# A change to a kernel

A Trainium2 kernel in raw Bass. Each change is traced through the code before it is run; then its result is given, and at the end why.

## The inputs

From the reference program:

~~~python
D_MODEL = 1024
BATCH = 1
SEQ = 256
DEPTH = 1
D_FF = 2816
F_GROUPS = 4
F_GROUP_CH = 128
F_WIDTH = F_GROUPS * F_GROUP_CH
DA_HEADS = 4
DA_HEAD_DIM = 64
DA_V_DIM = 2 * DA_HEAD_DIM
QK_WIDTH = DA_HEADS * 2 * DA_HEAD_DIM
V_WIDTH = DA_HEADS * DA_V_DIM
GATE_WIDTH = 2 * D_MODEL
IN_WIDTH = F_WIDTH + 2 * QK_WIDTH + V_WIDTH + GATE_WIDTH
REL_BUCKETS = 32
REL_MAX_DIST = 128
Q_BLOCK = 128
NORM_EPS = 1e-6
SUBLN_EPS = 1e-5
DEPTH_2 = 2
CHUNK = 64
N_A_LAYERS = DEPTH_2 // 2
N_B_LAYERS = DEPTH_2 - N_A_LAYERS
A_WIDTH = 2 * D_MODEL
A_GROUP_LEN = 128
A_HEAD_CH = 128
A_HEADS = A_WIDTH // A_HEAD_CH
B_HEAD_DIM = 64
B_HEADS = D_MODEL // B_HEAD_DIM
B_WIDTH = B_HEADS * B_HEAD_DIM
B_PREV_CHUNKS = 8
B_BAND = (B_PREV_CHUNKS + 1) * CHUNK
B_LEFT_PAD = B_PREV_CHUNKS * CHUNK
REL_CLIP = 256
N_REL = 2 * REL_CLIP + 1
EPS = 1e-6
NEG_INF = -1e30
_drawn_inputs = setup_inputs
def setup_inputs(seed=0):
    out = dict(first_inputs(seed))
    for name, value in second_inputs(seed + 1).items():
        if name != "x":
            out[name + "_2"] = value
    return out
def setup_inputs(seed=0):
    import zlib
    import numpy as np
    out = dict(_drawn_inputs(seed))
    spreads = {}
    factors = {'ffn1_norm': 4.879,
     'mix_norm': 2.947,
     'lambda_k1': 8.0,
     'lambda_q2': 8.0,
     'subln_g': 7.006,
     'ffn2_norm': 6.946,
     'a_norm_g_2': 3.753,
     'a_ln_g_2': 8.0,
     'a_ln_b_2': 8.0,
     'kv_norm_g_2': 8.0,
     'b_norm_g_2': 8.0,
     'final_norm_g_2': 2.843}
    for name, (base, spread) in spreads.items():
        noise = np.random.default_rng([zlib.crc32(name.encode()), seed]).standard_normal(out[name].shape)
        drawn = base * np.exp(spread * noise) if base else spread * noise
        out[name] = __import__('jax').numpy.asarray(drawn.astype(out[name].dtype))
    for name, factor in factors.items():
        out[name] = (out[name] * factor).astype(out[name].dtype)
    return out
~~~

## The kernel

This version passes the check below. Parts that the changes do not touch are left out, as marked.

~~~python
import itertools
from contextlib import ExitStack
import numpy as np
import concourse.bass as bass
from concourse import mybir
from concourse.alu_op_type import AluOpType as ALU
P = 128
TOK = 256
NT = TOK // P
D = 1024
KD = D // P
BC = 256
# ... lines 13 to 57 left out
WIDE = [("ffn1", k, i) for i in WIDE1 for k in ("gate", "up")] + [("ffn1", "gate", NF - 1)]
WIDE += [("mixin", k, 0) for k in ("q", "k", "uf")] + [("mixin", k, 1) for k in ("q", "k", "uf")]
WIDE += [("gates", k, i) for i in range(4) for k in ("ga", "gb")]
WIDE += [("ffn2", k, i) for i in range(1, NF) for k in ("gate", "up")]
WIDE += [("gmlp", k, i) for i in range(0, 7) for k in ("z", "u")] + [("gmlp", "z", 7)]
# ... lines 63 to 69 stand in the diff
RS_COL |= {(what, t): (c + t, 1) for t in range(NT) for what, c in (("first", 104), ("pair", 106))}
# ... lines 71 to 82 stand in the diff
    "x_in10": "x of token tile 1 loaded, its first half", "x_in11": "its second half",
    "first0": "first half of weight block 0 loaded", "first1": "first half of weight block 1 loaded",
    "xf0": "x^T of token tile 0 times the first gain, first half", "xf1": "its second half",
    "xf2": "that of token tile 1, first half", "xf3": "its second half",
    "gc_ps": "first gain by features in a bank", "gc": "and in SBUF", "rb": "powers of the first norm along columns",
    "hi_first": "hi part of the first half of block 1",
    "const_in": "lambda vectors, subln gain and DFT matrices loaded",
    "gain0": "norm gains loaded into GAIN[0]", "gain1": "norm gains loaded into GAIN[1]",
    "ident": "identity (2 steps)", "half": "the exponent -1/2",
    "pair0": "pairs of blocks multiplied for token tile 0", "pair_silu": "first gate of the second layer, tile 0",
# ... lines 93 to 112 left out
    "lam": "VectorE's steps of lambda", "lam_act": "exponentials of lambda",
    "m_q": "Q -> SBUF", "m_v": "V -> SBUF", "m_uf": "Fourier input -> SBUF",
    "m_s": "score banks", "m_add": "bias added", "m_max": "row maxima", "m_neg": "negated maxima",
    "m_exp": "exponentials", "m_rcp": "1 / row sums", "m_c2": "lambda / row sum", "m_t2": "second softmax scaled",
    "m_attn": "attention rows", "m_pT_ps": "attention transposed", "m_pT": "and in SBUF", "m_pv": "attention * V",
    "m_on": "o -> SBUF", "m_sq": "o squared", "m_ssq": "sums of o squared", "m_onn": "o normalised (4 a step)",
    "m_oT": "o transposed", "m_oT_hi": "its hi part", "m_oT_lo": "its lo part",
    "m_t1_ps": "half of the channel DFT", "m_t1a": "token tile 0 of all of it in SBUF (3)", "m_t1b": "token tile 1 (3)",
    "m_ft_ps": "half of the token DFT, cosine and sine part", "m_ft_cos": "all of the cosine part in SBUF (2)",
# ... lines 122 to 127 stand in the diff
    "a_mix": "tokens mixed", "a_zu": "b_s added",
    "b_hb": "relative bias loaded", "b_mask": "chunk mask in it", "b_k": "K -> SBUF", "b_q": "Q -> SBUF",
    "b_v": "V -> SBUF", "b_s": "score banks (4 an iteration)", "b_add": "bias added (3)", "b_max": "row maxima (2)",
    "b_neg": "negated maxima (2)", "b_exp": "exponentials (8)", "b_rcp": "1 / row sums", "b_p": "rows times them (2)",
    "b_pT_ps": "probabilities transposed (3)", "b_pTa": "banks G, U of them in SBUF (2)", "b_pTb": "bank R",
    "b_pv": "(probabilities * V)^T", "b_sz": "silu(z)",
}
def build(nc, T, out):
# ... lines 136 to 138 left out
    with ctx:
# ... lines 140 to 149 left out
        RAW = [sb(f"raw{s}", KD * BC) for s in range(NRAW)]
        HI_ALL, LO_ALL = sb("hi", NHL * KD * BC, f32r), sb("lo", NHL * KD * BC, f32r)
        HI, LO = ([a[:, s * KD * BC:(s + 1) * KD * BC] for s in range(NHL)] for a in (HI_ALL, LO_ALL))
        X = sb("residual", NT * D)
        XN = sb("xn", NT * D)
        xn1 = cursor[0] - 4 * D
        HH_LAST, HL_LAST = at("h_hi_last", 512, f32r, xn1), at("h_lo_last", 512, f32r, xn1 + 2 * KB)
        XT_ALL = sb("xT", 2 * KD * TOK, f32r)
        XT = [XT_ALL[:, c * KD * TOK:(c + 1) * KD * TOK] for c in range(2)]
        GAIN = [sb("gain0", D), sb("gain1", D)]
# ... lines 160 to 163 left out
        IDENT = sb("ident", P)
        ST = sb("stats", 112)
        HALF = sb("minus_half", 4)
        r0 = region(16 * KB)
        XK_ALL = at("xTk", 2 * KD * TOK, f32r, r0)
        XK = [XK_ALL[:, c * KD * TOK:(c + 1) * KD * TOK] for c in range(2)]
# ... lines 170 to 198 left out
        HB = at("bias2", HEADS2 * TOK, f32, a0)
        PTB = at("probsT", 4 * 3 * P, f32, a0 + 16 * KB)
        V2 = [at(f"v2_{b}", 512, f32, a0 + (22 + 2 * b if b < 3 else 36) * KB) for b in range(4)]
        HH2 = [at(f"h_hi_c{b}", 512, f32r, a0 + (28 + 2 * b) * KB) for b in range(2)]
        HL2 = [at(f"h_lo_c{b}", 512, f32r, a0 + (32 + 2 * b) * KB) for b in range(2)]
# ... lines 204 to 210 stand in the diff
        def v3(ap, a):
            return ap.rearrange("p (a c) -> p a c", a=a)
        def fbc(ap, n):
            return ap.unsqueeze(2).broadcast_to([ap.shape[0], ap.shape[1], n])
        def cols_of(w, j):
# ... lines 216 to 218 left out
        w_in, a_in, w_kv, w_qz = T["w_in"][0], T["a_w_in_2"][0], T["w_kv_2"], T["b_w_qz_2"][0]
        COLS = {("ffn1", "gate"): (T["ffn1_wg"][0], 0), ("ffn1", "up"): (T["ffn1_wu"][0], 0),
# ... lines 221 to 228 left out
        def load_block(sp, n):
# ... lines 230 to 235 left out
            if kind == "yab":
                dst = v3(RAW[s][:, :], KD)
                sp.dma_start(dst[:, 0:4, :], cols_of(T["w_fourier_out"][0], i)).then_inc(full[s], 16)
                sp.dma_start(dst[:, 4:8, :], cols_of(T["w_attn_out"][0], i)).then_inc(full[s], 16)
            elif (ph, kind) in ROWS:
                dst = RAW[s][:, :].rearrange("p (r c) -> p r c", r=2)
                sp.dma_start(dst, rows_of(ROWS[ph, kind], i)).then_inc(full[s], 16)
# ... lines 243 to 245 left out
        def load_half(sp, n, half):
            w, j = COLS[BLOCKS[n][:2]]
            rows = slice(4 * half, 4 * half + 4)
            sp.dma_start(v3(RAW[n][:, :], KD)[:, rows, :], cols_of(w, j + BLOCKS[n][2])[:, rows, :]).then_inc(
# ... lines 250 to 264 left out
        def hi(act, n):
            if n < NB:
                act.wait_ge(full[n % NRAW], LANDED[n])
                if n >= NHL:
                    act.wait_ge(S["used"], n - NHL + 1)
                act.activation(HI[n % NHL][:, :], RAW[n % NRAW][:, :], ACT.Copy).then_inc(S["hi"], 1)
        def lo(dve, n):
            if n < NB:
                dve.wait_ge(S["hi"], n + 1)
                dve.tensor_tensor(LO[n % NHL][:, :], RAW[n % NRAW][:, :], HI[n % NHL][:, :].bitcast(f32),
                                  ALU.subtract).then_inc(S["lo"], 1)
# ... lines 276 to 280 left out
        def lo_half(dve, n, half):
# ... lines 282 to 284 left out
            op = dve.tensor_tensor(LO[n % NHL][:, c], RAW[n % NRAW][:, c], HI[n % NHL][:, c].bitcast(f32), ALU.subtract)
            if half:
                op.then_inc(S["lo"], 1)
        def load_x(engine, t, c):
            engine.dma_start(X[:, t * D + c * 512:t * D + (c + 1) * 512],
                             T["x"][0, t * P:(t + 1) * P, c * 512:(c + 1) * 512]).then_inc(S[f"x_in{t}{c}"], 16)
        def load_gain_first(engine):
            engine.dma_start(G8, T[GAINS[0]][0].rearrange("(k p) -> k p", p=P)).then_inc(S["gain0"], 16)
# ... lines 293 to 299 stand in the diff
            wh, wl = v3(HI[n % NHL][:, :], KD), v3(LO[n % NHL][:, :], KD)
            for f in range(2):
                o = (other if f and other else bank)[:, f * TOK:(f + 1) * TOK]
                if f and other_free:
                    pe.wait_ge(*other_free)
                for k in range(nk):
                    if half_way and f == 0 and k == nk // 2:
                        pe.wait_ge(S["xt_lo"], half_way)
# ... lines 308 to 315 left out
        def wide_to_features(pe, b, banks, free, x=None):
# ... lines 317 to 331 left out
            of_lo(banks[0], slice(0, P), False).then_inc(S["wide"], 1)
            pe.wait_ge(*free[1])
            of_lo(banks[1], slice(P, 2 * P), True)
            of_hi(banks[1], slice(P, 2 * P), False).then_inc(S["used"], 1)
        def summed(b, f):
            return S["wide_sum"], 2 * NTHW[b] + f + 1
        def to_tokens(pe, n, bank, x, tiles=range(NT), half_way=0, ks=range(KD)):
            wh, wl = v3(HI[n % NHL][:, :], KD), v3(LO[n % NHL][:, :], KD)
            for t in tiles:
                o = bank[:, t * BC:(t + 1) * BC]
                for k in ks:
                    if half_way and k == KD // 2:
                        pe.wait_ge(S["xt_lo"], half_way)
# ... lines 345 to 349 left out
        def pair_to_tokens(pe, n, bank, x, t, half_way=0, ks=range(KD)):
# ... lines 351 to 353 left out
            for k in ks:
                if half_way and k == KD // 2:
                    pe.wait_ge(S["xt_lo"], half_way)
# ... lines 357 to 395 left out
        def contract_last(pe, ph, q=None):
            a, b = COUNT[ph] - 2, COUNT[ph] - 1
            contract_ready(pe, ph, a)
            contract_part(pe, ph, a, 0)
            contract_ready(pe, ph, b)
            contract_part(pe, ph, b, 0, (0,)).then_inc(S["acc_end"], 1)
# ... lines 402 to 412 stand in the diff
                b = 2 * t + half
                pe.wait_ge(S["xn"], rows_done(g, t, half))
                for k in range(4):
                    c = t * D + (4 * half + k) * P
                    end = pe.transpose(xt_bank(q, b)[:, k * P:(k + 1) * P], XN[:, c:c + P], IDENT[:, :])
                end.then_inc(S["xt_ps"], 1)
        def busy(pe, n):
            for _ in range(n):
                pe.matmul(ACC[2][:, 0:P], IDENT[:, :], IDENT[:, :], start=True, stop=True)
# ... lines 422 to 426 left out
        def x_transposes(pe, t, half):
# ... lines 428 to 432 left out
            end.then_inc(S["xt_ps"], 1)
        def power_row(pe, t):
            c = RS_COL["norm", 0, t][0]
            pe.wait_ge(S["rsqrt"], RS_ORDER.index(("norm", 0, t)) + 1)
            pe.transpose(RB[t], ST[:, c:c + 1].broadcast_to([P, P]), IDENT[:, :]).then_inc(S["rb"], 1)
        def pe_start(pe):
# ... lines 439 to 441 left out
            pe.transpose(ACC[1][:, 0:KD], G8, IDENT[0:KD, 0:KD]).then_inc(S["gc_ps"], 1)
# ... lines 443 to 462 left out
            pe.wait_ge(S["xt_lo"], 3)
            to_tokens(pe, 1, U, XT, (1,), half_way=4).then_inc(S["used"], 1)
# ... lines 465 to 476 left out
        def pe_ffn(pe, ph, q, after=None):
            for i in range(NF):
# ... lines 479 to 486 left out
                if i == 0:
                    pe.wait_ge(S["silu"], H0[ph])
                    pe.wait_ge(S["xt_lo"], 4 * q + 1)
# ... lines 490 to 492 left out
                    pair_to_tokens(pe, n, G, XT, 0, ks=range(6, KD)).then_inc(S["pair0"], 1)
                    pe.wait_ge(S["xt_lo"], 4 * q + 3)
                    pair_to_tokens(pe, n, U, XT, 1, half_way=4 * q + 4).then_inc(S["used"], 2)
                else:
                    if ph == "ffn1":
                        if i == NF - 1:
                            wide_to_features(pe, (ph, "gate", i), (G, U), [summed((ph, "up", i - 1), f) for f in range(2)])
                        else:
                            pe.wait_ge(S["silu"], H0[ph] + i)
                            to_features(pe, n, G, XT).then_inc(S["used"], 1)
# ... lines 503 to 519 left out
                    if ph == "ffn1" and i == NF - 1:
                        to_features(pe, n + 1, G, XT, other=U, other_free=summed((ph, "gate", i), 1)).then_inc(S["used"], 1)
                    elif ph == "ffn1":
                        to_features(pe, n + 1, U, XT).then_inc(S["used"], 1)
# ... lines 524 to 606 left out
        def pe_mixin(pe):
            n = NTH["mixin", "v", 0]
            pe.wait_ge(S["lo"], n + 1)
            pe.wait_ge(S["xt_lo"], 4 + 1)
# ... lines 611 to 613 left out
            pair_to_tokens(pe, n, M, XT, 0, ks=range(6, KD)).then_inc(S["pair0"], 1)
            pe.wait_ge(S["xt_lo"], 4 + 3)
            pair_to_tokens(pe, n, ACC[1], XT, 1, half_way=4 + 4).then_inc(S["used"], 2)
# ... lines 617 to 637 left out
        def pe_gates(pe):
            def wide(kind, i, free):
                pe.wait_ge(S["lo"], NTH["gates", kind, i] + 1)
                wide_to_features(pe, ("gates", kind, i), GATE_BANKS[kind, i], free)
            def sums(kind, i):
                return [summed(("gates", kind, i), f) for f in range(2)]
            def branches(i, banks, free, other=None):
# ... lines 645 to 648 left out
                to_features(pe, n, banks[0], FT, 0, 4).then_inc(S["yab_f"], 1)
# ... lines 650 to 652 left out
                if other:
                    to_features(pe, n, banks[1], OT, 4, 4, other=other, first_half="g_half").then_inc(S["used"], 1)
                else:
                    to_features(pe, n, banks[1], OT, 4, 4).then_inc(S["used"], 1)
# ... lines 657 to 682 left out
        def one_to_tokens(pe, n, bank, place, t, ks=range(KD)):
# ... lines 684 to 691 left out
        def pe_gmlp(pe):
            n = NTH["vgate", "v", 0]
            pe.wait_ge(S["lo"], n + 2)
            pe.wait_ge(S["xt_lo"], 12 + 1)
            pair_to_tokens(pe, n, ACC[0], XT, 0, half_way=12 + 2).then_inc(S["pair0"], 1)
            pe.wait_ge(S["lo"], n + 3)
            pe.wait_ge(S["res"], 12)
# ... lines 699 to 702 left out
            pe.wait_ge(S["xt_lo"], 12 + 3)
            pair_to_tokens(pe, n, ACC[2], XT, 1, half_way=12 + 4).then_inc(S["used"], 2)
            pe.wait_ge(S["lo"], n + 4)
            one_to_tokens(pe, n + 3, ACC[1], 1, 0).then_inc(S["pair0"], 1)
            pair_to_tokens(pe, n + 2, ACC[3], XT, 1).then_inc(S["used"], 2)
            for m in (2, 3):
                pe.wait_ge(S["lo"], n + 2 * m + 2)
                pe.wait_ge(S["a_v"], 2 * (m - 2) + 1)
                pair_to_tokens(pe, n + 2 * m, VGB[m % 2][0], XT, 0).then_inc(S["pair0"], 1)
                pe.wait_ge(S["a_v"], 2 * (m - 2) + 2)
                pair_to_tokens(pe, n + 2 * m, VGB[m % 2][1], XT, 1).then_inc(S["used"], 2)
# ... lines 714 to 738 left out
            for i in range(2, 8):
# ... lines 740 to 750 left out
                else:
# ... lines 752 to 755 left out
                    to_features(pe, NTH[u], U, XT, other=G, first_half="u_half").then_inc(S["used"], 1)
            contract_last(pe, "gmlp", 4)
        PT_ORDER = [(U, G, R)] * 4
        WK = ((G, U), (ACC[1], ACC[2]), (ACC[2], ACC[3]), (ACC[0], ACC[1]))
# ... lines 760 to 782 left out
        def b_pT(pe, i):
            for bank in PT_ORDER[i]:
                pe.wait_ge(S["b_p"], 2 * i + 1 + (bank is R))
# ... lines 786 to 808 left out
                                skip_group_check=True)
            end.then_inc(S["b_pv"], 1)
        def pe_chunk(pe):
            n = NTH["chunk", "v", 0]
            pe.wait_ge(S["lo"], n + 1)
# ... lines 814 to 831 stand in the diff
            wide(("chunk", "k", 1), WK[1], ((S["b_v"], 2), summed(("chunk", "q", 0), 0)), XK_ALL)
            wide(("chunk", "q", 1), WQ[1], (summed(("chunk", "q", 0), 1), summed(("chunk", "z", 0), 1)))
            b_pT(pe, 0)
            pe.wait_ge(S["lo"], n + 9)
            pair_to_tokens(pe, n + 7, M, XK, 0).then_inc(S["pair0"], 1)
            pe.wait_ge(*summed(("chunk", "k", 1), 0))
            pair_to_tokens(pe, n + 7, ACC[1], XK, 1).then_inc(S["used"], 2)
# ... lines 839 to 870 left out
        def half_row(t, c):
            return slice(t * D + c * 512, t * D + (c + 1) * 512)
        def square(act, g, t, c):
            act.activation(SA[:, :] if (t, c) == (1, 0) else XN[:, half_row(t, c)], X[:, half_row(t, c)], ACT.Square,
                           scale=D ** -0.5,
                           accum_out=ST[:, 4 * g + 2 * t + c:4 * g + 2 * t + c + 1]).then_inc(S["ssq"], 1)
        def variance(dve, g, t):
            dve.wait_ge(S["ssq"], squares_done(g, t))
            c = RS_COL["norm", g, t][0]
# ... lines 880 to 882 left out
        def power(pool, what):
            c, w = RS_COL[what]
            pool.wait_ge(S["var"], RS_ORDER.index(what) + 1)
            pool.tensor_tensor(ST[:, c:c + w], ST[:, c:c + w], HALF[:, 0:w], ALU.pow).then_inc(S["rsqrt"], 1)
        def power_first(pool, t):
# ... lines 888 to 895 stand in the diff
            for n in range(2):
                dve.scalar_tensor_tensor(out=dst[:, half_row(t, n)], in0=X[:, half_row(t, n)], scalar=ST[:, c:c + 1],
                                         in1=GAIN[g % 2][:, n * 512:(n + 1) * 512], op0=ALU.mult,
                                         op1=ALU.mult).then_inc(S["xn"], 1)
        def add_acc(dve, t, c, scale):
            dve.scalar_tensor_tensor(out=X[:, half_row(t, c)], in0=ACC[2 * t + c][:, :], scalar=scale,
                                     in1=X[:, half_row(t, c)], op0=ALU.mult, op1=ALU.add).then_inc(S["res"], 1)
        def xt_dst(x, b):
            t, half = b // 2, b % 2
            return v3(x[:, :], KD)[:, 4 * half:4 * half + 4, t * P:(t + 1) * P]
        def xt_hi(act, q, x, b):
            act.wait_ge(S["xt_ps"], 4 * q + b + 1)
            act.activation(xt_dst(x[0], b), v3(xt_bank(q, b)[:, :], 4), ACT.Copy).then_inc(S["xt_hi"], 1)
        def xt_lo(dve, q, x, b):
# ... lines 910 to 915 stand in the diff
            dve.wait_ge(S["xt_ps"], b + 1)
            dve.tensor_tensor(xf(b), v3(XBANK[b][:, :], 4), fbc(GC[:, 4 * (b % 2):4 * (b % 2) + 4], P),
                              ALU.mult).then_inc(S[f"xf{b}"], 1)
        def normed(b):
            return v3(XTN[:, b * 512:(b + 1) * 512], 4)
        def norm_first(dve, b):
            dve.wait_ge(S["rb"], b // 2 + 1)
            dve.wait_ge(S[f"xf{b}"], 1)
            dve.tensor_tensor(normed(b), xf(b), RB[b // 2].unsqueeze(1).broadcast_to([P, 4, P]), ALU.mult).then_inc(S["xn"], 1)
        def xt_hi_first(act, b):
            act.wait_ge(S["xn"], b + 1)
            act.activation(xt_dst(XT[0], b), normed(b), ACT.Copy).then_inc(S["xt_hi"], 1)
        def xt_lo_first(dve, b):
            dve.wait_ge(S["xt_hi"], b + 1)
            dve.tensor_tensor(xt_dst(XT[1], b), normed(b), xt_dst(XT[0], b).bitcast(f32), ALU.subtract).then_inc(S["xt_lo"], 1)
        def h_hi(act, ph, i):
# ... lines 932 to 936 left out
            if ph in ("ffn1", "ffn2") and i == 0:
                act.wait_ge(S["hT"], 1 if ph == "ffn1" else 2)
                act.activation(HH[:, :], M[:, :], ACT.Copy).then_inc(S["hh"], 1)
# ... lines 940 to 943 left out
            act.activation(h_parts(ph, i)[0][:, :], H[:, :], ACT.Copy).then_inc(S["hh"], 1)
        LAST = D + 512
        def act_end(act):
            act.wait_ge(S["gain1"], 16 * 4)
            for c, bank in enumerate((G, U)):
                act.activation(bank[:, :], GAIN[1][:, c * 512:(c + 1) * 512], ACT.Copy).then_inc(S["end_gain"], 1)
            for t, c in ((0, 0), (0, 1), (1, 0)):
                act.wait_ge(S["res"], 16 + 2 * t + c + 1)
                square(act, 7, t, c)
            for n, k in enumerate((31, 108)):
                act.wait_ge(S["res"], 19 + n + 1)
                cols = slice(LAST + n * BC, LAST + (n + 1) * BC)
                act.activation(XN[:, cols], X[:, cols], ACT.Square, scale=D ** -0.5,
                               accum_out=ST[:, k:k + 1]).then_inc(S["ssq"], 1)
            k = RS_COL["norm", 7, 1][0]
            act.wait_ge(S["rsqrt"], RS_ORDER.index(("norm", 7, 1)) + 1)
            act.wait_ge(S["end_xg"], 1)
            o = XN[:, half_row(1, 0)]
# ... lines 962 to 969 stand in the diff
                    square(act, g, t, c)
                hi(act, n + 2 + t)
                xt_hi(act, q, x, 2 * t)
                xt_hi(act, q, x, 2 * t + 1)
        def wide_act(act, b, banks, dst, f, scale=1.0):
            if f:
                act.wait_ge(S["used"], NTH[b] + 1)
            else:
                act.wait_ge(S["wide"], NTHW[b] + 1)
            act.activation(dst[:, f * TOK:(f + 1) * TOK], banks[f][:, TOK:512], ACT.Copy,
                           scale=scale).then_inc(S["wide_r"], 1)
        def act_ffn2(act):
# ... lines 982 to 998 left out
            for half, (h, count, hh) in enumerate((("f_h", 1, "f_hh"), ("h", H0["ffn2"] + NF, "hh"))):
                c = slice(half * TOK, (half + 1) * TOK)
                act.wait_ge(S[h], count)
                act.activation(HH_LAST[:, c], H[:, c], ACT.Copy).then_inc(S[hh], 1)
# ... lines 1003 to 1020 left out
        def act_ffn(act, ph):
            for i in range(NF if ph == "ffn1" else 1):
# ... lines 1023 to 1043 left out
                else:
# ... lines 1045 to 1047 left out
                    else:
                        for t in range(NT):
                            c = slice(t * BC, (t + 1) * BC)
                            k = RS_COL["norm", 0, t][0]
                            act.activation(SA[:, c], G[:, c], ACT.Silu, scale=ST[:, k:k + 1]).then_inc(S[("silu_first", "silu")[t]], 1)
# ... lines 1053 to 1074 left out
        def t1_act(act, n):
            act.wait_ge(S["m_t1_ps"], n)
            for bank, dst, sem in ((M, SA, "m_t1a"), (R, SB, "m_t1b")):
                half = bank[:, 0:4 * NCH].rearrange("p (g c k) -> p g c k", g=2, c=2)
                full = dst[:, :].rearrange("p (g c k) -> p g c k", g=2, c=2)
                act.activation(full[:, :, :, 0:NCH], half, ACT.Copy).then_inc(S[sem], 1)
                for c, sign in enumerate((1.0, -1.0)):
                    act.activation(full[:, :, c, NCH:P], half[:, :, c, 63:0:-1], ACT.Copy, scale=sign).then_inc(S[sem], 1)
        def m_pT_act(act, j):
# ... lines 1084 to 1086 left out
            act.activation(PT1[0][:, :], ACC[0][:, :], ACT.Copy).then_inc(S["m_pT"], 1)
            act.wait_ge(S["m_pT_ps"], 2 * j + 2)
            act.activation(PT1[1][:, :], ACC[1][:, :], ACT.Copy).then_inc(S["m_pT"], 1)
# ... lines 1090 to 1093 left out
        def ft_cos_act(act, j):
# ... lines 1095 to 1099 left out
            act.activation(y[:, :, 0:NCOS], cos, ACT.Copy).then_inc(S["m_ft_cos"], 1)
            act.activation(y[:, :, NCOS:TOK], cos_back, ACT.Copy).then_inc(S["m_ft_cos"], 1)
        def ft_hi_act(act, j):
            act.wait_ge(S["m_ft"], 2 * j + 2)
            act.activation(FT[0][:, 2 * j * TOK:2 * (j + 1) * TOK], FTS[:, :], ACT.Copy).then_inc(S["m_ft_hi"], 1)
        def oT_act(act, j):
            act.wait_ge(S["m_oT"], j + 1)
            act.activation(OT[0][:, 2 * j * TOK:2 * (j + 1) * TOK], OTB[j][:, :], ACT.Copy).then_inc(S["m_oT_hi"], 1)
        def m_v_act(act, t):
# ... lines 1109 to 1112 left out
            act.activation(V1[t][:, :], (M, ACC[1])[t][:, :], ACT.Copy).then_inc(S["m_v"], 1)
# ... lines 1114 to 1148 left out
        def act_gates(act):
# ... lines 1150 to 1199 left out
            for half, (h, hh) in enumerate((("g_h", "g_hh"), ("h", "hh"))):
                c = slice(half * TOK, (half + 1) * TOK)
                act.wait_ge(S[h], H0["gates"] + 4 if half else 1)
                act.activation(HH_LAST[:, c], H[:, c], ACT.Copy).then_inc(S[hh], 1)
# ... lines 1204 to 1209 left out
        def act_pair(act, n):
# ... lines 1211 to 1216 left out
            def square_x(m, t, c):
                act.wait_ge(S["res"], 8 + 2 * t + c + 1)
# ... lines 1219 to 1235 left out
        def act_gmlp(act):
# ... lines 1237 to 1296 left out
            act.activation(HH_LAST[:, 0:TOK], H[:, 0:TOK], ACT.Copy).then_inc(S["last_hh"], 1)
# ... lines 1298 to 1300 left out
            act.activation(HH_LAST[:, TOK:512], H[:, TOK:512], ACT.Copy).then_inc(S["hh"], 1)
        def act_chunk(act):
            n = NTH["chunk", "v", 0]
            def v(i):
# ... lines 1305 to 1308 left out
                act.activation(V2[i][:, :], (M, ACC[1])[i % 2][:, :], ACT.Copy).then_inc(S["b_v"], 1)
# ... lines 1310 to 1337 left out
            def p_t(i):
                if i:
                    act.wait_ge(S["b_pv"], i)
                for bank in PT_ORDER[i]:
                    if bank is not R:
                        two = slice(2, 4) if bank is U else slice(0, 2)
                        act.wait_ge(S["b_pT_ps"], pt_count(i, bank))
                        act.activation(v3(PTB[:, :], 4)[:, two, P:3 * P], v3(bank[:, :], 2),
                                       ACT.Copy).then_inc(S["b_pTa"], 1)
# ... lines 1347 to 1354 stand in the diff
            wide_q(0)
            hi(act, n + 7)
            wide_z(0)
            warm(act, ACT.Exp)
            hi(act, n + 8)
# ... lines 1360 to 1402 left out
            p_t(3)
            h_hi(act, "chunk", 3)
        def h_lo(dve, ph, i):
            dve.wait_ge(S["hh"], H0[ph] + i + 1)
            a, b = h_parts(ph, i)
# ... lines 1408 to 1431 stand in the diff
        def dve_end(dve):
            for c in range(2):
                dve.wait_ge(S["acc_end"], 12 + c + 1)
                add_acc(dve, 0, c, 1.0)
            variance(dve, 7, 0)
            k = RS_COL["norm", 7, 0][0]
            dve.wait_ge(S["rsqrt"], RS_ORDER.index(("norm", 7, 0)) + 1)
            for c in range(2):
                dve.wait_ge(S["end_gain"], c + 1)
                dve.scalar_tensor_tensor(out=XN[:, half_row(0, c)], in0=(G, U)[c][:, :], scalar=ST[:, k:k + 1],
                                         in1=X[:, half_row(0, c)], op0=ALU.mult, op1=ALU.mult).then_inc(S["xn"], 1)
# ... lines 1443 to 1447 left out
            dve.wait_ge(S["res"], 16 + 4)
            o = X[:, LAST + BC:LAST + 2 * BC]
            dve.scalar_tensor_tensor(out=o, in0=R[:, 0:BC], scalar=1.0, in1=o, op0=ALU.mult, op1=ALU.add).then_inc(S["res"], 1)
# ... lines 1451 to 1456 left out
            dve.wait_ge(S["rsqrt"], RS_ORDER.index(("norm", 7, 1)) + 1)
            dve.wait_ge(S["end_gain"], 2)
            for q in range(2):
                cols = slice(LAST + q * BC, LAST + (q + 1) * BC)
                dve.scalar_tensor_tensor(out=XN[:, cols], in0=U[:, q * BC:(q + 1) * BC], scalar=ST[:, k:k + 1],
                                         in1=X[:, cols], op0=ALU.mult, op1=ALU.mult).then_inc(S["end_q"], 1)
        def bias_prepare(dve):
# ... lines 1464 to 1487 left out
            dve.tensor_tensor(v3(rises[:, 0:n * h4], n), v3(low[:, 0:n * h4], n)[:, ::-1, :],
                              v3(low[:, h4:], n)[:, ::-1, :], ALU.subtract).then_inc(S["bias_rel"], 1)
            dve.tensor_tensor(rises[:, n * h4:(n + 1) * h4], RBI[:, 17 * h4:18 * h4], RBI[:, 0:h4],
                              ALU.subtract).then_inc(S["bias_rel"], 1)
            dve.tensor_tensor(rises[:, (n + 1) * h4:NSTEP * h4], RBI[:, 18 * h4:32 * h4], RBI[:, 17 * h4:31 * h4],
                              ALU.subtract).then_inc(S["bias_rel"], 1)
# ... lines 1494 to 1508 left out
        def bias_sign(act, s):
# ... lines 1510 to 1518 left out
            if s == 0:
                act.activation(B1_OF[:, :, 3, :], v3(SGN[0][:, :], NT), ACT.Identity, bias=BASE[:, 3:4],
                               scale=rise).then_inc(S["bias_prod"], 1)
            else:
                if s > 2:
                    act.wait_ge(S["bias_acc"], s - 2)
                act.activation(PROD[s % 2], SGN[s % 4][:, :], ACT.Copy, scale=rise).then_inc(S["bias_prod"], 1)
        def bias_out(act):
            act.wait_ge(S["bias_dve"], 3 * NSTEP)
            for h, bank in enumerate((M, R)):
                act.activation(B1_OF[:, :, h, :], v3(bank[:, :], NT), ACT.Copy).then_inc(S["bias_out"], 1)
# ... lines 1530 to 1547 left out
        def lambda_dve(dve):
# ... lines 1549 to 1557 left out
            dve.tensor_tensor(ST[:, LAM + 4:LAM + 5], ST[:, LAM + 3:LAM + 4], ST[:, LAM + 2:LAM + 3],
                              ALU.subtract).then_inc(S["lam"], 1)
# ... lines 1560 to 1563 left out
        def wide_dve(dve, b, banks, dst, f):
            dve.wait_ge(S["wide_r"], 2 * NTHW[b] + f + 1)
            o = dst[:, f * TOK:(f + 1) * TOK]
            dve.tensor_tensor(o, banks[f][:, 0:TOK], o, ALU.add).then_inc(S["wide_sum"], 1)
# ... lines 1568 to 1572 left out
        def dve_ffn2(dve):
            def h_last(up):
# ... lines 1575 to 1583 left out
                dve.tensor_tensor(HL_LAST[:, first], H[:, first], HH_LAST[:, first].bitcast(f32),
                                  ALU.subtract).then_inc(S["f_hl"], 1)
                dve.wait_ge(S["hh"], H0["ffn2"] + NF)
                dve.tensor_tensor(HL_LAST[:, second], H[:, second], HH_LAST[:, second].bitcast(f32),
                                  ALU.subtract).then_inc(S["hl"], 1)
# ... lines 1589 to 1781 left out
        def dve_gates(dve):
# ... lines 1783 to 1794 left out
            def gated_last():
# ... lines 1796 to 1814 left out
                dve.tensor_tensor(HL_LAST[:, second], H[:, second], HH_LAST[:, second].bitcast(f32),
                                  ALU.subtract).then_inc(S["hl"], 1)
            def wide(kind, i, dst):
                for f in range(2):
                    wide_dve(dve, ("gates", kind, i), GATE_BANKS[kind, i], dst, f)
# ... lines 1820 to 1852 left out
        def dve_pair(dve, n):
            def times_gain(t, c):
                dve.wait_ge(S["res"], 8 + 2 * t + c + 1)
                dve.wait_ge(S["gain1"], 16 * 2)
                dve.tensor_tensor(XN[:, half_row(t, c)], X[:, half_row(t, c)], GAIN[1][:, c * 512:(c + 1) * 512],
                                  ALU.mult).then_inc(S["a_xg"], 1)
            def variances(t):
# ... lines 1860 to 1863 left out
                dve.wait_ge(S["var"], RS_ORDER.index(("first", t)) + 1)
# ... lines 1865 to 1870 left out
            def both_norms(t):
                dve.wait_ge(S["rsqrt"], RS_ORDER.index(("pair", t)) + 1)
                dve.wait_ge(S["gain0"], 16 * 3)
                for c in range(2):
                    o = XN[:, half_row(t, c)]
                    dve.scalar_tensor_tensor(out=o, in0=o, scalar=ST[:, 106 + t:107 + t],
                                             in1=GAIN[0][:, c * 512:(c + 1) * 512], op0=ALU.mult,
                                             op1=ALU.mult).then_inc(S["xn"], 1)
# ... lines 1879 to 1905 left out
            for t in range(NT):
                dve.wait_ge(S["rsqrt"], RS_ORDER.index(("first", t)) + 1)
                for c in range(2):
                    o = X[:, half_row(t, c)]
                    dve.scalar_tensor_tensor(out=o, in0=o, scalar=ST[:, 104 + t:105 + t],
                                             in1=GAIN[1][:, c * 512:(c + 1) * 512], op0=ALU.mult,
                                             op1=ALU.mult).then_inc(S["xn"], 1)
        def dve_gmlp(dve):
# ... lines 1914 to 1918 left out
            def v_ln(i):
# ... lines 1920 to 1927 left out
                if i == 0:
                    dve.wait_ge(S["rsqrt"], RS_ORDER.index(("ln",)) + 1)
# ... lines 1930 to 1949 left out
            def gated_last():
# ... lines 1951 to 1955 left out
                dve.tensor_tensor(HL_LAST[:, 0:TOK], H[:, 0:TOK], HH_LAST[:, 0:TOK].bitcast(f32),
                                  ALU.subtract).then_inc(S["last_hl"], 1)
# ... lines 1958 to 1960 left out
                dve.tensor_tensor(HL_LAST[:, TOK:512], H[:, TOK:512], HH_LAST[:, TOK:512].bitcast(f32),
                                  ALU.subtract).then_inc(S["hl"], 1)
# ... lines 1963 to 2023 left out
        def b_softmax(dve, i):
# ... lines 2025 to 2032 left out
            dve.tensor_reduce(ST[:, 80:84], v3(XN[:, 0:D], 4), AX.X, ALU.max).then_inc(S["b_max"], 1)
# ... lines 2034 to 2039 left out
            dve.tensor_reduce(ST[:, 84:88], v3(XN[:, D:1536], 4), AX.X, ALU.max).then_inc(S["b_max"], 1)
# ... lines 2041 to 2053 left out
        def b_h(dve, i):
            dve.wait_ge(S["b_pv"], i + 1)
            dve.wait_ge(S["b_sz"], i + 1)
            dve.wait_ge(S["hl"], H0["chunk"] + i)
            dve.tensor_tensor(H[:, :], M[:, :], SA[:, :], ALU.mult).then_inc(S["h"], 1)
# ... lines 2059 to 2070 stand in the diff
            def k(i):
                for f in range(2):
                    wide_dve(dve, ("chunk", "k", i), WK[i], KT2, f)
            def q(i):
                for f in range(2):
# ... lines 2076 to 2134 left out
        def load_ln_params(pool, i):
            pool.dma_start(APAR[i % 2][:, :], T["a_par"][i, :].partition_broadcast(P)).then_inc(S[f"a_par{i % 2}"], 16)
        def load_w_s(pool):
            pool.wait_ge(S["lo"], NTH["ffn2", "gate", 2] + 1)
            pool.dma_start(WT[:, :], T["a_ws_t"]).then_inc(S["a_ws"], 16)
# ... lines 2140 to 2142 left out
        def store(engine, t, c):
            rows_out = out[0].rearrange("(t p) (n c) -> t n p c", p=P, n=2)
            engine.dma_start(rows_out[t, c], XN[:, half_row(t, c)]).then_inc(S["out_done"], 16)
        def store_quarter(engine, q):
            rows_out = out[0].rearrange("(t p) (n c) -> t n p c", p=P, n=4)
            engine.dma_start(rows_out[1, 2 + q], XN[:, LAST + q * BC:LAST + (q + 1) * BC]).then_inc(S["out_done"], 16)
        block = ctx.enter_context(nc.Block())
        @block.sync
        def _(sp):
# ... lines 2152 to 2168 left out
            for n in range(LEAD + 1, NB):
                b = BLOCKS[n - LEAD]
                if b == ("ffn1", "gate", 3):
                    load_gain(sp, 1)
                    for m, name in enumerate(("lambda_q1", "lambda_k1", "lambda_q2", "lambda_k2")):
                        sp.dma_start(LQ[:, m * DH:(m + 1) * DH], T[name][0].partition_broadcast(P)).then_inc(S["const_in"], 16)
                    sp.dma_start(SUBG[:, :], T["subln_g"][0].partition_broadcast(P)).then_inc(S["const_in"], 16)
                    sp.dma_start(CC[:, :], T["dft_ch"]).then_inc(S["const_in"], 16)
                    sp.dma_start(v3(CS[:, :], NT), T["dft_tok"]).then_inc(S["const_in"], 16)
                elif b == ("gates", "ga", 0):
                    load_gain(sp, 2)
                elif b == ("ffn2", "gate", 0):
                    load_gain(sp, 3)
# ... lines 2182 to 2189 stand in the diff
            store(sp, 0, 0)
            sp.wait_ge(S["xn"], rows_done(7, 0, 1))
            store(sp, 0, 1)
            for q in range(2):
                sp.wait_ge(S["end_q"], q + 1)
# ... lines 2195 to 2197 left out
        def _(pool):
            pool.memset(IDENT[:, :], 0.0).then_inc(S["ident"], 1)
# ... lines 2200 to 2213 left out
            pool.wait_ge(S["res"], 12)
# ... lines 2215 to 2222 left out
            pool.wait_ge(S["res"], 16)
# ... lines 2224 to 2226 left out
            pool.wait_ge(S["res"], 16 + 3)
            pool.wait_ge(S["gain1"], 16 * 4)
            pool.tensor_tensor(XN[:, half_row(1, 0)], X[:, half_row(1, 0)], GAIN[1][:, 0:512], ALU.mult).then_inc(S["end_xg"], 1)
# ... lines 2230 to 2300 left out
def kernel(**inputs):
    import concourse.bacc as bacc
    from concourse.bass_utils import run_bass_kernel_spmd
    arrays = {name: np.ascontiguousarray(a) for name, a in inputs.items()}
    ch, tk = np.arange(P), np.arange(TOK)
    ang_c = 2 * np.pi * (np.outer(ch, ch) % P) / P
    ang_t = 2 * np.pi * (np.outer(tk, tk) % TOK) / TOK
    cos, sin = np.cos(ang_c)[:, :NCH], np.sin(ang_c)[:, :NCH]
    arrays["dft_ch"] = (np.concatenate([cos, sin], 1) / np.sqrt(P * TOK)).astype(np.float32)
    dft = np.concatenate([np.cos(ang_t)[:, :NCOS], -np.sin(ang_t)[:, 1:NSIN + 1]], 1).reshape(NT, P, TOK)
    arrays["dft_tok"] = np.ascontiguousarray(dft.transpose(1, 0, 2)).astype(np.float32)
    arrays["steps"] = 0.5 - np.array(STEPS, np.float32)
# ... lines 2313 to 2318 stand in the diff
    out = nc.dram_tensor("out", (1, TOK, D), mybir.dt.float32, kind="ExternalOutput").ap()
    build(nc, T, out)
    r = run_bass_kernel_spmd(nc, [{"in_" + name: a for name, a in arrays.items()}], core_ids=[0])
    return r.results[0]["out"]
~~~

## The check

Each version is built for the chip and then run in the instruction-level simulator with its race detector on. The run must end, and the outputs must be finite and agree with the reference within bounds. A version can fail by a data race, a semaphore race, a deadlock, NaN or inf, wrong values, a read of memory that it has not written, or a refusal by the build. The simulator fills memory that was never written with NaN and refuses most reads of bytes that still belong to an earlier tile.

## Change 1, to the kernel above

~~~diff
--- before.py
+++ after.py
@@ -63,7 +63,7 @@
 WIDE += [b for b in BLOCKS if b[0] == "chunk" and b[1] in ("k", "q", "z")]
 NTHW = {b: n for n, b in enumerate(WIDE)}
 UNITS = [(0, 0), (0, 1), (1, 0), (1, 1), (2, 0), (2, 1), (4, 0), (4, 1), (3, 0), (3, 1),
-         (5, 0), (5, 1), (6, 0), (6, 1), (7, 0), (7, 1)]
+         (5, 0), (5, 1), (7, 0), (7, 1)]
 RS_COL = {("norm", g, t): (32 + 2 * g + t, 1) for g in (0, 1) for t in range(NT)}
 RS_COL |= {("head", 0): (74, 4), ("head", 1): (74, 4)}
 RS_COL |= {("norm", 2, t): (36 + t, 1) for t in range(NT)}
@@ -71,12 +71,11 @@
 RS_COL |= {("ln",): (72, 2)}
 RS_COL |= {("norm", g, t): (32 + 2 * g + t, 1) for g in (5, 7) for t in range(NT)}
 RS_ORDER = list(RS_COL)
-GAINS = ["ffn1_norm", "mix_norm", "ffn2_norm", "final_norm", "a_norm_g_2", "kv_norm_g_2", "b_norm_g_2",
-         "final_norm_g_2"]
+GAINS = ["ffn1_norm", "mix_norm", "ffn2_norm", "final_norm", "a_norm_g_2", None, None, "final_norm_g_2"]
 def rows_done(g, t, half=1):
     return 2 * UNITS.index((g, t)) + half + 1
 def squares_done(g, t):
-    return 2 * [u for u in UNITS if u[0] != 6].index((g, t)) + 2
+    return 2 * UNITS.index((g, t)) + 2
 SEMS = {
     "hi": "hi parts of weight blocks", "lo": "lo parts of weight blocks", "used": "weight blocks multiplied",
     "x_in00": "x of token tile 0 loaded, its first half", "x_in01": "its second half",
@@ -122,6 +121,7 @@
     "m_ft": "sine part added (2)", "m_ft_hi": "hi part of the DFT", "m_ft_lo": "its lo part",
     "a_xg": "half rows of X times the final norm's gain", "a_pair": "steps of the two norms' variances",
     "a_v": "v after gelu", "a_bn": "its statistics by 256", "a_mv": "its mean and variance (a token tile each)",
+    "xk_hi": "hi parts of x^T times the two vectors of the chunked attention (2 x 2 token tiles x 3 banks)",
     "a_mu": "its negated mean",
     "a_par0": "LayerNorm parameters loaded, even blocks", "a_par1": "odd blocks", "a_ws": "W_s^T of all heads loaded",
     "a_zero": "its masked part", "a_vg": "(v - mean) * gain (2 tiles)", "a_vs": "v after LayerNorm (2 tiles)",
@@ -204,7 +204,7 @@
         KT2, QT2 = SB, GAIN[0][:, 0:512]
         G, U, M, R = [ctx.enter_context(nc.psum_tensor(n, [P, 512], f32)) for n in ("pG", "pU", "pM", "pR")]
         ACC = [ctx.enter_context(nc.psum_tensor(f"pAcc{i}", [P, 512], f32)) for i in range(4)]
-        XBANK, XBANK_M, XBANK_B = (G, U, M, R), (G, U, R, ACC[0]), (ACC[2], ACC[3], R, ACC[0])
+        XBANK, XBANK_M = (G, U, M, R), (G, U, R, ACC[0])
         RB = (ACC[0][:, 0:P], ACC[3][:, 0:P])
         S = {n: ctx.enter_context(nc.semaphore("s_" + n)) for n in SEMS}
         full = [ctx.enter_context(nc.semaphore(f"s_full{s}")) for s in range(NRAW)]
@@ -293,7 +293,9 @@
         def load_gain(sp, n):
             w = T[GAINS[n]]
             w = w if len(w.shape) == 1 else w[0]
-            if n > 1:
+            if n == 7:
+                sp.wait_ge(S["xt_lo"], 24)
+            elif n > 1:
                 sp.wait_ge(S["xn"], rows_done(n - 2, 1))
             sp.dma_start(GAIN[n % 2][:, :], w.partition_broadcast(P)).then_inc(S[f"gain{n % 2}"], 16)
         def to_features(pe, n, bank, x, k0=0, nk=KD, half_way=0, other=None, first_half=None, other_free=None):
@@ -402,11 +404,25 @@
             contract_part(pe, ph, b, 0, (1,)).then_inc(S["acc_end"], 1)
             contract_part(pe, ph, a, 1).then_inc(S["used"], 1)
             contract_part(pe, ph, b, 1, (0,)).then_inc(S["acc_end"], 1)
-            if q is not None:
+            if q == 4:
+                transposes_k(pe, 0)
+            elif q is not None:
                 transposes(pe, q, 0)
             contract_part(pe, ph, b, 1, (1,)).then_inc(S["used"], 1)
         def xt_bank(q, b):
-            return (XBANK_B if q == 5 else XBANK_M if q in (1, 4) else XBANK)[b]
+            return (XBANK_M if q == 1 else XBANK)[b]
+        XK_BANK = ((G, U, R), (ACC[0], ACC[2], ACC[3]))
+        XK_PART = (range(0, 2), range(2, 4), range(4, KD))
+        def transposes_k(pe, t):
+            for j, ks in enumerate(XK_PART):
+                pe.wait_ge(S["xn"], rows_done(5, t, j // 2))
+                for k in ks:
+                    end = pe.transpose(xk_bank(t, k), XN[:, t * D + k * P:t * D + (k + 1) * P], IDENT[:, :])
+                end.then_inc(S["xt_ps"], 1)
+        def xk_bank(t, k):
+            j = min(k // 2, 2)
+            place = k - XK_PART[j][0]
+            return XK_BANK[t][j][:, place * P:(place + 1) * P]
         def transposes(pe, q, t):
             g = q if q < 3 else q + 1
             for half in range(2):
@@ -814,18 +830,16 @@
             pe.wait_ge(S["xt_lo"], 16 + 1)
             pe.wait_ge(S["lo"], n + 2)
             pair_to_tokens(pe, n, M, XK, 0, half_way=16 + 2, ks=range(0, 6))
-            transposes(pe, 4, 1)
+            transposes_k(pe, 1)
             pair_to_tokens(pe, n, M, XK, 0, ks=range(6, KD)).then_inc(S["pair0"], 1)
             pe.wait_ge(S["xt_lo"], 16 + 3)
             pair_to_tokens(pe, n, ACC[1], XK, 1, half_way=16 + 4).then_inc(S["used"], 2)
-            transposes(pe, 5, 0)
-            transposes(pe, 5, 1)
             def wide(b, banks, free, x=None):
                 pe.wait_ge(S["lo"], NTH[b] + 1)
                 wide_to_features(pe, b, banks, free, x)
             def sums(kind, i):
                 return [summed(("chunk", kind, i), f) for f in range(2)]
-            wide(("chunk", "k", 0), WK[0], [(S["xt_lo"], 16 + 4)] * 2, XK_ALL)
+            wide(("chunk", "k", 0), WK[0], [(S["xt_lo"], 20 + 1)] * 2, XK_ALL)
             wide(("chunk", "q", 0), WQ[0], [(S["xt_lo"], 24)] * 2)
             wide(("chunk", "z", 0), WZ[0], ((S["b_v"], 1), (S["xt_lo"], 24)))
             b_scores(pe, 0)
@@ -888,8 +902,8 @@
             pool.wait_ge(S["var"], RS_ORDER.index(("first", t)) + 1)
             pool.tensor_tensor(ST[:, 104 + t:105 + t], ST[:, 38 + 2 * t:39 + 2 * t], HALF[:, 0:1],
                                ALU.pow).then_inc(S["rsqrt"], 1)
-        def rows(dve, g, t, dst, rstd_of=None):
-            what = ("norm", g if rstd_of is None else rstd_of, t)
+        def rows(dve, g, t, dst):
+            what = ("norm", g, t)
             c = RS_COL[what][0]
             dve.wait_ge(S["rsqrt"], RS_ORDER.index(what) + 1)
             dve.wait_ge(S[f"gain{g % 2}"], 16 * (g // 2 + 1))
@@ -910,6 +924,34 @@
             dve.wait_ge(S["xt_hi"], 4 * q + b + 1)
             dve.tensor_tensor(xt_dst(x[1], b), v3(xt_bank(q, b)[:, :], 4), xt_dst(x[0], b).bitcast(f32),
                               ALU.subtract).then_inc(S["xt_lo"], 1)
+        CG = GAIN[1][:, 0:2 * KD]
+        def gain_of(norm, k):
+            return CG[:, KD * norm + k:KD * norm + k + 1]
+        def xk_to(x, t, k):
+            return v3(x[:, :], KD)[:, k, t * P:(t + 1) * P]
+        def xk_hi(act, norm, t, j):
+            act.wait_ge(S["xt_ps"], 16 + 3 * t + j + 1)
+            act.wait_ge(S["gain1"], 16 * 3)
+            if norm:
+                act.wait_ge(S["xt_lo"], 16 + 2 * t + j // 2 + 1)
+            for k in XK_PART[j]:
+                end = act.activation(xk_to((XT if norm else XK)[0], t, k), xk_bank(t, k), ACT.Copy, scale=gain_of(norm, k))
+            end.then_inc(S["xk_hi"], 1)
+        def xk_lo(dve, norm, t, j):
+            x = XT if norm else XK
+            dve.wait_ge(S["xk_hi"], 6 * norm + 3 * t + j + 1)
+            for k in XK_PART[j]:
+                end = dve.scalar_tensor_tensor(out=xk_to(x[1], t, k), in0=xk_bank(t, k), scalar=gain_of(norm, k),
+                                               in1=xk_to(x[0], t, k).bitcast(f32), op0=ALU.mult, op1=ALU.subtract)
+            if j:
+                end.then_inc(S["xt_lo"], 1)
+        def rows_plain(dve, g, t):
+            what = ("norm", g, t)
+            c = RS_COL[what][0]
+            dve.wait_ge(S["rsqrt"], RS_ORDER.index(what) + 1)
+            for n in range(2):
+                dve.tensor_scalar(XN[:, half_row(t, n)], X[:, half_row(t, n)], ST[:, c:c + 1], None,
+                                  ALU.mult).then_inc(S["xn"], 1)
         def xf(b):
             return v3(XTF[:, b * 512:(b + 1) * 512], 4)
         def xt_first(dve, b):
@@ -962,8 +1004,25 @@
             act.activation(o, o, ACT.Copy, scale=ST[:, k:k + 1]).then_inc(S["end_row"], 1)
             act.wait_ge(S["end_row"], 1)
             store(act, 1, 0)
+        def act_turn_twice(act, r, g, n):
+            for t in range(NT):
+                for c in range(2):
+                    act.wait_ge(S["res"], 4 * r + 2 * t + c + 1)
+                    square(act, g, t, c)
+                if t:
+                    hi(act, n + 2)
+                for j in range(3):
+                    xk_hi(act, 0, t, j)
+            for j in range(3):
+                xk_hi(act, 1, 0, j)
+            hi(act, n + 3)
+            for j in range(3):
+                xk_hi(act, 1, 1, j)
         def act_turn(act, r, g, q, x, n):
             hi(act, n + 1)
+            if q == 4:
+                act_turn_twice(act, r, g, n)
+                return
             for t in range(NT):
                 for c in range(2):
                     act.wait_ge(S["res"], 4 * r + 2 * t + c + 1)
@@ -1347,8 +1406,6 @@
             v(0)
             hi(act, n + 4)
             v(1)
-            for b in range(4):
-                xt_hi(act, 5, XT, b)
             hi(act, n + 5)
             wide_k(0)
             hi(act, n + 6)
@@ -1408,24 +1465,34 @@
             src = M if ph in ("ffn1", "ffn2") and i == 0 else H
             dve.tensor_tensor(b[:, :], src[:, :], a[:, :].bitcast(f32), ALU.subtract).then_inc(S["hl"], 1)
         def dve_turn(dve, r, g, q, ph, scale, x, n):
+            def x_rows(t):
+                if q == 4:
+                    rows_plain(dve, g, t)
+                else:
+                    rows(dve, g, t, XN)
+            def x_lo(t):
+                if q == 4:
+                    for j in range(3):
+                        xk_lo(dve, 0, t, j)
+                else:
+                    xt_lo(dve, q, x, 2 * t)
+                    xt_lo(dve, q, x, 2 * t + 1)
             lo_half(dve, n + 1, 0)
             for c in range(2):
                 dve.wait_ge(S["acc_end"], 3 * r + c + 1)
                 add_acc(dve, 0, c, scale)
             lo_half(dve, n + 1, 1)
             variance(dve, g, 0)
-            rows(dve, g, 0, XN)
+            x_rows(0)
             dve.wait_ge(S["acc_end"], 3 * r + 3)
             add_acc(dve, 1, 0, scale)
-            xt_lo(dve, q, x, 0)
-            xt_lo(dve, q, x, 1)
+            x_lo(0)
             dve.wait_ge(S["used"], NTH[ph, CONTRACT[ph], COUNT[ph] - 1] + 1)
             add_acc(dve, 1, 1, scale)
             variance(dve, g, 1)
-            rows(dve, g, 1, XN)
+            x_rows(1)
             lo_half(dve, n + 2, 0)
-            xt_lo(dve, q, x, 2)
-            xt_lo(dve, q, x, 3)
+            x_lo(1)
             lo_half(dve, n + 2, 1)
             if r < 3:
                 lo(dve, n + 3)
@@ -2059,12 +2126,11 @@
         def dve_chunk(dve):
             n = NTH["chunk", "v", 0]
             dve_turn(dve, 3, 5, 4, "gmlp", 1.0, XK, n)
-            for t in range(NT):
-                dve.wait_ge(S["xt_ps"], 16 + 2 * t + 2)
-                rows(dve, 6, t, XN, rstd_of=5)
+            for j in range(3):
+                xk_lo(dve, 1, 0, j)
             lo(dve, n + 3)
-            for b in range(4):
-                xt_lo(dve, 5, XT, b)
+            for j in range(3):
+                xk_lo(dve, 1, 1, j)
             lo(dve, n + 4)
             dve.wait_ge(S["b_hb"], 16)
             dve.memset(v3(HB[:, :], HEADS2)[0:CHUNK, :, 0:CHUNK], NEG).then_inc(S["b_mask"], 1)
@@ -2182,8 +2248,8 @@
                 elif b == ("ffn2", "gate", 1):
                     load_gain(sp, 4)
                 elif b == ("gmlp", "z", 0):
-                    load_gain(sp, 5)
-                    load_gain(sp, 6)
+                    sp.wait_ge(S["xn"], rows_done(3, 1))
+                    sp.dma_start(CG, T["chunk_gains"]).then_inc(S["gain1"], 16)
                 load_block(sp, n)
             load_gain(sp, 7)
             sp.wait_ge(S["xn"], rows_done(7, 0, 0))
@@ -2313,6 +2379,8 @@
     parts = [arrays.pop(name).reshape(AW // BC, BC) for name in ("a_ln_g_2", "a_ln_b_2", "a_b_s_2")]
     arrays["a_par"] = np.concatenate(parts, axis=1)
     arrays["a_ws_t"] = np.ascontiguousarray(arrays.pop("a_w_s_2")[0].transpose(2, 0, 1)).reshape(P, HEADS2 * P)
+    gains = [arrays.pop(name).reshape(KD, P) for name in ("kv_norm_g_2", "b_norm_g_2")]
+    arrays["chunk_gains"] = np.ascontiguousarray(np.concatenate(gains).T)
     nc = bacc.Bacc("TRN2", target_bir_lowering=False, num_devices=1)
     T = {name: nc.dram_tensor("in_" + name, a.shape, mybir.dt.from_np(a.dtype), kind="ExternalInput").ap()
          for name, a in arrays.items()}
~~~

### Trace

1. Hunks in order.
- `WIDE`/`UNITS`: unit 6 dropped, so `rows_done(7,...)` moves down by 4; `squares_done` keeps its values.
- `GAINS` 5 and 6 become None; new semaphore `xk_hi`; `XBANK_B` removed.
- `load_gain`: n == 7 waits on `xt_lo` 24.
- `contract_last`, `transposes_k`, `xk_bank`: q = 4 transposes go to `XK_BANK` = (G, U, R), (ACC[0], ACC[2], ACC[3]), three `xt_ps` increments a tile.
- `pe_chunk`: `transposes_k(pe, 1)`; q = 5 transposes removed; the wait before `WK[0]` becomes `xt_lo` 21.
- `rows` loses `rstd_of`; new `CG`, `xk_hi`, `xk_lo`, `rows_plain`.
- `act_turn_twice`; `xt_hi(act, 5, ...)` removed; `dve_turn`, `dve_chunk` use `xk_lo`.
- SP: one DMA into `CG` = `GAIN[1][:, 0:16]` on `gain1` replaces two gain loads; host builds `chunk_gains`, shape (128, 16).

2. `xn` counts. Unit (5,0) has index 10: `rows_done(5,0,0)` = 21, `(5,0,1)` = 22, tile 1 gives 23, 24; unit 7 gives 25 to 28. `rows_plain` increments twice a tile, as `rows` did. `transposes_k` uses j // 2 = 0, 0, 1; k = 0..3 lie in the first 512 columns, k = 4..7 in the second. The counts agree.

3. `xt_ps`: 16 before q = 4, then 17, 18, 19 for tile 0 and 20, 21, 22 for tile 1. `xk_hi` waits `16 + 3 * t + j + 1`, the same numbers. `xk_hi` semaphore: ACT order (0,0,j) = 1..3, (0,1,j) = 4..6, (1,0,j) = 7..9, (1,1,j) = 10..12; `6 * norm + 3 * t + j + 1` matches. `xt_lo` increments only for j = 1, 2: 17, 18 (XK tile 0), 19, 20 (XK tile 1), 21, 22 (XT tile 0), 23, 24 (XT tile 1). PE's waits 17, 18, 19, 20, 24 keep their meaning. `gain1`: loads 1, 3, `CG`, 7 give 16, 32, 48, 64, so `16 * 3` and `16 * 4` hold; the `CG` DMA waits `rows_done(3, 1)` as load 5 did, and load 7 waits `xt_lo` 24, after the last reader of `CG`.

4. Values. `chunk_gains[p, 8 * norm + k]` is gain `norm` at feature 128k + p, and `gain_of(norm, k)` is that column, a per-partition scalar for a transposed block. `xk_lo` forms bank × gain − hi. Each operation has one PSUM tensor input and an fp32 pointer scalar in SBUF; no rule is broken. `xk_bank`: k = 4..7 give places 0..3, 512 columns, one bank.

5. Deadlock? ACT's `hi(act, n + 2)` now comes after the squares of tile 1; DVE needs it in `lo_half(dve, n + 2, 0)`, after `x_rows(1)`, which needs only those squares. Its `used` wait depends on NHL, which is left out. `xk_hi(act, 0, 1, j)` needs `xt_ps` 20, which PE gives after `xt_lo` 18 and `xn` 23; neither needs later ACT work. DVE's `xk_lo(dve, 1, 0, j)` needs `xk_hi` 7..9, which need `xt_lo` 17, 18. `lo(dve, n + 3)` follows `hi(act, n + 3)`, which follows (1,0,2). No cycle shows.

6. ACT against DVE on one bank. The Trainium skill, PSUM — Partial Sum Buffer, states that a ScalarE read and a VectorE read of one bank collide even at disjoint columns, which is why k is split by bank. First pass: DVE reads bank j after `xk_hi` count j; ACT is then on bank j + 1. Second pass: ACT rereads G, U after `xt_lo` 17, R after 18, ACC[0], ACC[2] after 19, ACC[3] after 20, all after DVE's first reads. DVE's second reads wait on `xk_hi` 7..12. These pairs are ordered.

7. PE's transposes into the banks. Tile 0 goes to G, U, R; before, it used G and U only. R's earlier readers in `gmlp` are left out; `xn` 22 comes late on DVE. Tile 1 goes to ACC[0], ACC[2], ACC[3] after `xn` 23, which follows `add_acc` of all four ACC banks through the chain res, square, variance, power. That closes it. `busy` writes ACC[2]; where it is called is left out.

8. ACT's write of `XT[0]` in the second pass. PE's last `gmlp` reads of XT precede the transposes counted in `xt_ps`, and matmuls complete in program order, so `xt_ps` 17 covers them.

9. PE's overwrite of G and U. `WK[0]` = (G, U), free = `[(S["xt_lo"], 20 + 1)] * 2`. Value 21 is the increment at the end of `xk_lo(dve, 1, 0, 1)`, the last read of U; the reads of G in j = 0 come earlier on DVE with no increment of their own. ACT's rereads of G and U are covered, since DVE waited `xk_hi` 7 and 8 first. DVE's queue is FIFO, and the old `xt_lo` 20 relied on a count too; G's DVE reads sit before the incrementing instruction on the same engine, so 21 covers them. `WQ[0]` and `WZ[0]` wait 24, after every read of R, ACC[0], ACC[2], ACC[3]. M and ACC[1], written by `pair_to_tokens`, are not in `XK_BANK`.

10. Waits lost with removed blocks. `transposes(pe, 5, ...)` waited `xn` up to the old 28, ordering the DVE writes of XN for unit 6; those writes are gone too. `rows(dve, 6, ...)` waited `xt_ps` and `gain0` 64. XN's next DVE writes in `b_softmax` follow `xk_hi` 12, which follows `xt_ps` 22, so PE's reads of XN are done. `QT2` = `GAIN[0][:, 0:512]` is no longer loaded by a DMA; its last readers are `both_norms`. `rows` waited `gain1` 48; DVE now reads `CG` only after `xk_hi`, whose ACT side waited `gain1` 48.

11. Same-engine neighbours. `rows_plain` reads `ST` after `rsqrt`, X after the res chain; it overwrites XN, which `square` wrote, after `ssq`. Within `xk_hi` and `xk_lo` each instruction writes a distinct block. The `CG` DMA overwrites `GAIN[1]` columns read by `times_gain` and the unit 3 rows, all on DVE before `xn` 20. `load_gain(sp, 7)` now waits earlier work than `store`, and SP has issued all blocks before it. XK's region `r0` is written at the same point as before. `act_turn_twice` drops nothing that `act_turn` did: `hi` n + 1, n + 2, n + 3 all remain.

12. Weighing. All counts of `xn`, `xt_ps`, `xt_lo`, `xk_hi` and `gain1` agree, and no printed access is left unordered. The riskiest new access is PE's write to G and U for `WK[0]` while the second pass still reads them; `(S["xt_lo"], 20 + 1)` closes it. The earlier use of R for tile 0 rests on lines left out. The forecast is a pass.

Verdict before the run: it passes the check (chance of passing: 66 in 100).

### Result

The version passed the check. It also gave the right result on a Trainium2 chip.

## Why change 1 passed

A near version failed with a data race:

~~~text
PsumBankConflict: PSUM bank conflict (core 0): DVE READ(pG) and the earlier Activation READ(pG) both use PSUM bank 0, partitions 0-31, and nothing orders them: the earlier instruction is Activation instruction #517 and engine DVE is only synchronized with Activation instructions through #514.
Prior Instruction I-1882 : ACT Activation out=[dt.float32r@xTk_71_set+768:[[4096, 128], [1, 128]]] in=[dt.float32@pG_set+384:[[512, 128], [1, 128]], 0, dt.float32@gain1_61_set+3:[[1024, 128], [1, 1]], 0] func=ActivationFunctionType.Copy  update:S[s_xk_hi]++1
[cut]
~~~

From that version to this one (the hunks that bear on the fault; 9 others are left out):

~~~diff
--- before.py
+++ after.py
@@ -406,9 +405,23 @@
             contract_part(pe, ph, a, 1).then_inc(S["used"], 1)
             contract_part(pe, ph, b, 1, (0,)).then_inc(S["acc_end"], 1)
-            if q is not None:
+            if q == 4:
+                transposes_k(pe, 0)
+            elif q is not None:
                 transposes(pe, q, 0)
             contract_part(pe, ph, b, 1, (1,)).then_inc(S["used"], 1)
         def xt_bank(q, b):
-            return (XBANK_M if q in (1, 4) else XBANK)[b]
+            return (XBANK_M if q == 1 else XBANK)[b]
+        XK_BANK = ((G, U, R), (ACC[0], ACC[2], ACC[3]))
+        XK_PART = (range(0, 2), range(2, 4), range(4, KD))
+        def transposes_k(pe, t):
+            for j, ks in enumerate(XK_PART):
+                pe.wait_ge(S["xn"], rows_done(5, t, j // 2))
+                for k in ks:
+                    end = pe.transpose(xk_bank(t, k), XN[:, t * D + k * P:t * D + (k + 1) * P], IDENT[:, :])
+                end.then_inc(S["xt_ps"], 1)
+        def xk_bank(t, k):
+            j = min(k // 2, 2)
+            place = k - XK_PART[j][0]
+            return XK_BANK[t][j][:, place * P:(place + 1) * P]
         def transposes(pe, q, t):
             g = q if q < 3 else q + 1
@@ -913,22 +926,24 @@
                               ALU.subtract).then_inc(S["xt_lo"], 1)
         CG = GAIN[1][:, 0:2 * KD]
-        def gain_of(norm, b, k):
-            c = KD * norm + 4 * (b % 2) + k
-            return CG[:, c:c + 1]
-        def xk_hi(act, norm, x, b):
-            act.wait_ge(S["xt_ps"], 16 + b + 1)
+        def gain_of(norm, k):
+            return CG[:, KD * norm + k:KD * norm + k + 1]
+        def xk_to(x, t, k):
+            return v3(x[:, :], KD)[:, k, t * P:(t + 1) * P]
+        def xk_hi(act, norm, t, j):
+            act.wait_ge(S["xt_ps"], 16 + 3 * t + j + 1)
             act.wait_ge(S["gain1"], 16 * 3)
-            for k in range(4):
-                act.activation(xt_dst(x[0], b)[:, k, :], xt_bank(4, b)[:, k * P:(k + 1) * P], ACT.Copy,
-                               scale=gain_of(norm, b, k)).then_inc(S["xk_hi"], 1)
-        def xk_lo(dve, norm, b):
+            if norm:
+                act.wait_ge(S["xt_lo"], 16 + 2 * t + j // 2 + 1)
+            for k in XK_PART[j]:
+                end = act.activation(xk_to((XT if norm else XK)[0], t, k), xk_bank(t, k), ACT.Copy, scale=gain_of(norm, k))
+            end.then_inc(S["xk_hi"], 1)
+        def xk_lo(dve, norm, t, j):
             x = XT if norm else XK
-            place = XK_ORDER.index((norm, b))
-            for k in range(4):
-                dve.wait_ge(S["xk_hi"], 4 * place + k + 1)
-                end = dve.scalar_tensor_tensor(out=xt_dst(x[1], b)[:, k, :], in0=xt_bank(4, b)[:, k * P:(k + 1) * P],
-                                               scalar=gain_of(norm, b, k), in1=xt_dst(x[0], b)[:, k, :].bitcast(f32),
-                                               op0=ALU.mult, op1=ALU.subtract)
-            end.then_inc(S["xt_lo"], 1)
+            dve.wait_ge(S["xk_hi"], 6 * norm + 3 * t + j + 1)
+            for k in XK_PART[j]:
+                end = dve.scalar_tensor_tensor(out=xk_to(x[1], t, k), in0=xk_bank(t, k), scalar=gain_of(norm, k),
+                                               in1=xk_to(x[0], t, k).bitcast(f32), op0=ALU.mult, op1=ALU.subtract)
+            if j:
+                end.then_inc(S["xt_lo"], 1)
         def rows_plain(dve, g, t):
             what = ("norm", g, t)
~~~

The rule comes from the Trainium skill, PSUM — Partial Sum Buffer: a ScalarE read and a VectorE read of one bank × quadrant at once collide, even at disjoint columns. The message agrees with it.

The weak place is `xk_hi` against `xk_lo`, which both read each transposed bank. In the near version every activation incremented `xk_hi`, and DVE waited per block: `dve.wait_ge(S["xk_hi"], 4 * place + k + 1)`. The prior instruction I-1882 reads `pG_set+384` (3 × 128) with `gain1_61_set+3` and writes `xTk_71_set+768` (3 × 256), so it is k = 3 of bank G in the first pass, Activation #517. DVE was synchronized through #514, three earlier, which fits k = 0; the DVE read is cut off and is likely the k = 0 `scalar_tensor_tensor` of `xk_lo`.

Here `end.then_inc(S["xk_hi"], 1)` stands after the loop over `XK_PART[j]`, and `dve.wait_ge(S["xk_hi"], 6 * norm + 3 * t + j + 1)` stands before DVE's loop, so in each pass DVE enters a bank after ACT's last read of it in that pass. Each j has its own bank in `XK_BANK`. For the second pass, `act.wait_ge(S["xt_lo"], 16 + 2 * t + j // 2 + 1)` (17, 17, 18, 19, 19, 20) keeps ACT's rereads behind DVE's first reads. The near version's `xk_hi` lacked that wait too; its effect alone is not run.

The trace in hindsight. Step 6 decided it, though step 12 ranked the `WK[0]` write as riskier than the pair the near version broke. Step 6 has one false phrase and one that says too little. "after `xk_hi` count j": the first-pass count is 3t + j + 1. "which is why k is split by bank": the near version also gave each group a bank; the single increment per bank closes it. Steps 5 (NHL, `lo_half`), 7 (readers of R, `busy`), 9 (banks of `WQ`, `WZ`) and 10 (`b_softmax`, readers of `GAIN[0]`) rested on left-out lines. The run settles them: no deadlock, no race reported, and a right result on the chip. Three smaller statements are inexact. Step 5's `xt_ps` 20 holds for j = 0 only and its `xn` 23 for j = 0 and 1; j = 1 and 2 need `xt_ps` 21 and 22, the last after `xn` 24. Step 9 says that `WZ[0]` waits 24, but its first bank waits `b_v` 1; PE has already passed the 24 of `WQ[0]` by then. Step 10's "no longer loaded by a DMA" is true of load 6 alone, since loads 2 and 4 still fill `GAIN[0]`.

To carry over. When ScalarE and VectorE both read one PSUM bank, check that the second engine's wait counts the first engine's last read of that bank, not the block at hand. If the bank is read again in a second pass, check for the wait in the other direction as well.
